# A change to a kernel

A Trainium2 kernel in Tile for eight cores. Each change is traced through the code before it is run; then its result is given, and at the end why.

## The inputs

From the reference program:

~~~python
D_MODEL = 1024
BATCH = 1
SEQ = 1024
DEPTH = 2
N_META = 16
BLK = 128
PAD_LEAD = BLK - N_META
D_MIX = 2 * D_MODEL
N_MIXERS = 4
D_GROUP = D_MIX // N_MIXERS
HEAD_DIM = 64
N_HG = D_GROUP // HEAD_DIM
FOX_HEADS = N_HG
MLA_HEADS = N_HG
MLA_NOPE = HEAD_DIM
MLA_ROPE = 32
MLA_V = HEAD_DIM
MLA_Q_RANK = D_MODEL // 4
MLA_KV_RANK = D_MODEL // 8
DSA_HEADS = N_HG
DSA_KV = 2
IDX_HEADS = 8
IDX_DIM = 64
TOPK_MAX = 256
SWA_HEADS = N_HG
SWA_KV = 2
WINDOW = 128
REL_BUCKETS = 32
REL_MAX_DIST = 128
ROPE_BASE = 10000.0
LN_EPS = 1e-5
RMS_EPS = 1e-6
NEG = -1e30
ALPHA = (2 * DEPTH) ** 0.25
BETA = (8 * DEPTH) ** -0.25
VALUE_COLS = ('a_v', 'c_v', 'd_v')
D_IN = sum(s for _, s in IN_COLS)
kernel_name = 'hymba_fox_mla_dsa_swa_deepnorm'
_drawn_inputs = setup_float32
def setup_float32(seed: int = 0) -> dict:
    key = jax.random.key(0)
    ks = jax.random.split(key, 16)
    f32 = jnp.float32
    col_scale = jnp.asarray(np.concatenate(
        [np.full((s,), BETA if name in VALUE_COLS else 1.0, dtype=np.float32) for name, s in IN_COLS]))
    ukv_scale = jnp.concatenate([jnp.ones((MLA_HEADS, MLA_NOPE), f32),
                                 jnp.full((MLA_HEADS, MLA_V), BETA, f32)], axis=-1).reshape(-1)
    return {
        'x': jax.random.normal(ks[0], (BATCH, SEQ, D_MODEL), f32),
        'meta_tokens': jax.random.normal(ks[1], (N_META, D_MODEL), f32),
        'ln0_g': 1.0 + 0.02 * jax.random.normal(ks[2], (D_MODEL,), f32),
        'ln0_b': 0.02 * jax.random.normal(ks[3], (D_MODEL,), f32),
        'rel_bias': 0.5 * jax.random.normal(ks[4], (REL_BUCKETS, DSA_HEADS + SWA_HEADS), f32),
        'w_in': jax.random.normal(ks[5], (DEPTH, D_MODEL, D_IN), f32) * D_MODEL ** -0.5 * col_scale,
        'b_f': 1.0 + 0.1 * jax.random.normal(ks[6], (DEPTH, FOX_HEADS), f32),
        'mla_gq': 1.0 + 0.02 * jax.random.normal(ks[7], (DEPTH, MLA_Q_RANK), f32),
        'mla_gkv': 1.0 + 0.02 * jax.random.normal(ks[8], (DEPTH, MLA_KV_RANK), f32),
        'w_uq': jax.random.normal(ks[9], (DEPTH, MLA_Q_RANK, MLA_HEADS * (MLA_NOPE + MLA_ROPE)), f32) * MLA_Q_RANK ** -0.5,
        'w_ukv': jax.random.normal(ks[10], (DEPTH, MLA_KV_RANK, MLA_HEADS * (MLA_NOPE + MLA_V)), f32) * MLA_KV_RANK ** -0.5 * ukv_scale,
        'sinks': 0.5 * jax.random.normal(ks[11], (DEPTH, SWA_HEADS), f32),
        'w_out': jax.random.normal(ks[12], (DEPTH, D_MIX, D_MODEL), f32) * D_MIX ** -0.5 * BETA,
        'ln_g': 1.0 + 0.02 * jax.random.normal(ks[13], (DEPTH, D_MODEL), f32),
        'ln_b': 0.02 * jax.random.normal(ks[14], (DEPTH, D_MODEL), f32),
    }
def setup_float32(seed=0):
    import zlib
    import numpy as np
    out = dict(_drawn_inputs(seed))
    spreads = {}
    factors = {'meta_tokens': 8.0,
     'ln0_g': 2.778,
     'ln0_b': 2.973,
     'rel_bias': 8.0,
     'b_f': 8.0,
     'mla_gq': 8.0,
     'mla_gkv': 8.0,
     'w_uq': 6.925,
     'w_ukv': 4.798,
     'sinks': 8.0}
    for name, (base, spread) in spreads.items():
        noise = np.random.default_rng([zlib.crc32(name.encode()), seed]).standard_normal(out[name].shape)
        drawn = base * np.exp(spread * noise) if base else spread * noise
        out[name] = __import__('jax').numpy.asarray(drawn.astype(out[name].dtype))
    for name, factor in factors.items():
        out[name] = (out[name] * factor).astype(out[name].dtype)
    return out
def setup_inputs():
    return {k: jnp.asarray(v).astype(jnp.bfloat16) for k, v in setup_float32(0).items()}
~~~

## The kernel

This version passes the check below. Parts that the changes do not touch are left out, as marked.

~~~python
import math
from contextlib import ExitStack
import numpy as np
import ml_dtypes
import concourse.bass as bass
import concourse.tile as tile
from concourse import mybir
from concourse.kernels.custom_comms.mesh import tile_mesh_allgather_device, tile_mesh_alltoall_device
F32 = mybir.dt.float32
F16 = mybir.dt.float16
BF = mybir.dt.bfloat16
ALU = mybir.AluOpType
ACT = mybir.ActivationFunctionType
AX = mybir.AxisListType.X
GROUPS = [list(range(8))]
NB = 8
TOKS = 130
BIG = 1.0e30
MS = 256.0
NBIS = 14
# ... lines 21 to 71 left out
def kernel(tc: tile.TileContext, ins: dict, outs: list) -> None:
    nc = tc.nc
    pid = nc.sync.partition_id()
    ctx = ExitStack()
    tabs = {k: nc.inline_tensor(v, name="tab_" + k) for k, v in _tables().items()}
    hank = nc.dram_tensor("hankel_rows", [2, 384], F16)
    with ctx:
        cp = ctx.enter_context(tc.tile_pool(name="const", bufs=1))
        wp = ctx.enter_context(tc.tile_pool(name="weights", bufs=1))
        ap_ = ctx.enter_context(tc.tile_pool(name="acts", bufs=1))
        kp = ctx.enter_context(tc.tile_pool(name="work", bufs=1))
        sp = ctx.enter_context(tc.tile_pool(name="small", bufs=2))
        pb = ctx.enter_context(tc.psum_pool(name="psb", bufs=2))
        ps = ctx.enter_context(tc.psum_pool(name="pss", bufs=4))
        _body(tc, nc, pid, ins, outs, tabs, hank, cp, wp, ap_, kp, sp, pb, ps)
def _body(tc, nc, pid, ins, outs, tabs, hank, cp, wp, apool, kp, sp, pb, ps):
    V, S, G, T, Q = nc.vector, nc.scalar, nc.gpsimd, nc.tensor, nc.sync
    def big():
        return pb.tile([128, 1024], F32, name="big", tag="big")
    def sm():
        return ps.tile([128, 512], F32, name="sm", tag="sm")
    def ctile(name, shape, dt):
        return cp.tile(shape, dt, name=name, tag=name)
    x_sb = kp.tile([128, 1024], BF, name="x_sb", tag="rl", bufs=2)
    xm_sb = kp.tile([2, 1024], BF, name="xm_sb", tag="rl", bufs=2)
# ... lines 97 to 109 stand in the diff
    rows = {}
    r0 = 0
    def vec_rows(key, src, n):
        nonlocal r0
        Q.dma_start(out=vraw[r0 : r0 + n, :], in_=src)
        rows[key] = r0
        r0 += n
    vec_rows("ln0_g", ins["ln0_g"][:].rearrange("(c p) -> c p", p=128), 8)
    vec_rows("ln0_b", ins["ln0_b"][:].rearrange("(c p) -> c p", p=128), 8)
    for l in range(2):
        vec_rows(("ln_g", l), ins["ln_g"][l, :].rearrange("(c p) -> c p", p=128), 8)
        vec_rows(("ln_b", l), ins["ln_b"][l, :].rearrange("(c p) -> c p", p=128), 8)
        vec_rows(("gq", l), ins["mla_gq"][l, :].rearrange("(c p) -> c p", p=128), 2)
        vec_rows(("gkv", l), ins["mla_gkv"][l, :].rearrange("(c p) -> c p", p=128), 1)
    for k, dt in [("eye16", F16), ("eyeb", BF), ("flip16", F16), ("causT", BF), ("utri", F32), ("ohcd", BF), ("dmask", F32),
                  ("rope", F32), ("idxmeta", F32), ("iota8", F32), ("halves", F32)]:
        load_const(k, dt)
    eye16, eyeb, flip, causT = C["eye16"], C["eyeb"], C["flip16"], C["causT"]
    idxm = ctile("idxm", [128, 1040], F32)
    Q.dma_start(out=idxm[:, 0:1024], in_=tabs["idxm"][:, bass.ds(1024 - pid * 128, 1024)])
    Q.dma_start(out=idxm[:, 1024:1040], in_=tabs["idxmeta"][:, :])
    rope_own = ctile("rope_own", [32, 2, TOKS], F32)
    for h in range(2):
        Q.dma_start(out=rope_own[:, h, 0:128], in_=tabs["rope"][32 * h : 32 * h + 32, bass.ds(pid * 128, 128)])
        Q.dma_start(out=rope_own[:, h, 128:130], in_=tabs["rope"][32 * h : 32 * h + 32, bass.ds(pid * 2 + 1024, 2)])
    ones32 = ctile("ones32", [128, 128], F32)
# ... lines 136 to 142 stand in the diff
    vraw32 = ctile("vraw32", [54, 128], F32)
    V.tensor_copy(vraw32[:], vraw[:])
    pt = sm()
    T.transpose(pt[:, 0:54], vraw32[:], C["eye32"][0:54, 0:54])
    V.tensor_copy(vecs[:], pt[:, 0:54])
    def vcol(key, c=0):
        r = rows[key] + c
        return vecs[:, r : r + 1]
# ... lines 151 to 157 stand in the diff
    p0 = sm()
    T.matmul(p0[0:1, 0:384], lhsT=relb[:, 1:2], rhs=C["ohcd"][:, 384:768], start=True, stop=True)
    V.tensor_tensor(hrow[:, 1, :], p0[0:1, 0:384], C["dmask"][:], op=ALU.add)
    Q.dma_start(out=hank[:, :].rearrange("(o a) b -> o a b", o=1), in_=hrow[:])
    HK, HM, HMM = [], [], []
    for b in range(2):
        hk = ctile(f"hk{b}", [128, 256], F16)
        Q.dma_start(out=hk[:], in_=bass.AP(hank, b * 384, [[1, 128], [1, 256]]))
        hm = ctile(f"hm{b}", [16, 128], F16)
        Q.dma_start(out=hm[:], in_=bass.AP(hank, b * 384 + 128, [[1, 16], [1, 128]]))
        hmm = ctile(f"hmm{b}", [16, 16], F16)
        Q.dma_start(out=hmm[:], in_=bass.AP(hank, b * 384 + 112, [[1, 16], [1, 16]]))
        HK.append(hk)
        HM.append(hm)
        HMM.append(hmm)
    flipm = flip[0:16, 112:128]
    sraw = ctile("sraw", [1, 4], BF)
    Q.dma_start(out=sraw[:, 0:2], in_=ins["sinks"][:, :].rearrange("l o -> o l"))
    Q.dma_start(out=sraw[:, 2:4], in_=ins["b_f"][:, :].rearrange("l o -> o l"))
    sraw32 = ctile("sraw32", [1, 4], F32)
    V.tensor_copy(sraw32[:], sraw[:])
    sbc = ctile("sbc", [128, 4], F32)
    p0 = sm()
# ... lines 181 to 187 stand in the diff
            G.memset(QK[nm][r:128, :], 0.0)
    G.memset(QK["Qa"][64:66, :], 1.0)
    for nm, r in (("Ka", 96), ("Kc", 64), ("Kd", 64), ("KB2", 96)):
        G.memset(QK[nm][r : r + 2, :], MS)
    for nm in ("Va", "Vc", "Vd", "VB", "VBl"):
        QK[nm] = apool.tile([128, 9, 128], F16, name=nm, tag=nm)
        G.memset(QK[nm][:, :, 64:128], 0.0 if nm == "VBl" else 1.0)
    H = apool.tile([128, 8, TOKS], F32, name="H", tag="H")
    xh = apool.tile([128, 8, TOKS], F16, name="xh", tag="xh")
    xl = apool.tile([128, 8, TOKS], F16, name="xl", tag="xl")
    def split(hi, lo, src):
        V.tensor_copy(hi, src)
        V.tensor_tensor(lo, src, hi, op=ALU.subtract)
    xn = kp.tile([128, 1024], F32, name="xn", tag="sc")
    xnm = kp.tile([2, 1024], F32, name="xnm", tag="tmp")
    for src, dst, n in ((x_sb, xn, 128), (xm_sb, xnm, 2)):
        st = sp.tile([128, 2, 6], F32, name="st", tag="st")
        for h in range(2):
# ... lines 206 to 214 stand in the diff
        T.transpose(p0[:, 0:128], xn[:, 128 * c : 128 * c + 128], C["eye32"][:])
        T.transpose(p0[:, 128:130], xnm[:, 128 * c : 128 * c + 128], C["eye32"][0:2, 0:2])
        V.tensor_scalar(H[:, c, :], p0[:, 0:TOKS], vcol("ln0_g", c), vcol("ln0_b", c), op0=ALU.mult, op1=ALU.add)
    split(xh[:], xl[:], H[:])
    for l in range(2):
        _layer(tc, nc, pid, ins, outs, l, locals())
def _layer(tc, nc, pid, ins, outs, l, E):
    V, S, G, T, Q = nc.vector, nc.scalar, nc.gpsimd, nc.tensor, nc.sync
    cp, wp, apool, kp, sp, pb, ps = (E[k] for k in ("cp", "wp", "apool", "kp", "sp", "pb", "ps"))
    big, sm, split, vcol, C = (E[k] for k in ("big", "sm", "split", "vcol", "C"))
    eye16, eyeb, flip, causT, flipm = (E[k] for k in ("eye16", "eyeb", "flip", "causT", "flipm"))
    HK, HM, HMM, H, xh, xl, sbc, ones32, inv_sqrt = (E[k] for k in ("HK", "HM", "HMM", "H", "xh", "xl", "sbc", "ones32", "inv_sqrt"))
    idxm, rope_own, c256, sinkv = (E[k] for k in ("idxm", "rope_own", "c256", "sinkv"))
    first = l == 0
    w3 = ins["w_in"][l, :, :].rearrange("(k p) n -> p k n", p=128)
    def wtile(name, shape, dt=BF):
        return wp.tile(shape, dt, name=name, tag=name)
    WL = kp.tile([128, 8, 416], BF, name="WL", tag="PT", bufs=2)
# ... lines 233 to 245 stand in the diff
    Q.dma_start(out=WH[:, :, 0:64], in_=w3[:, :, bass.ds(pid * 64 + O_AQ, 64)])
    Q.dma_start(out=WH[:, :, 64:128], in_=w3[:, :, bass.ds(pid * 64 + O_AK, 64)])
    Q.dma_start(out=WH[:, :, 128:192], in_=w3[:, :, bass.ds(pid * 64 + O_CQ, 64)])
    Q.dma_start(out=WH[:, :, 192:256], in_=w3[:, :, bass.ds(grp + O_CK, 64)])
    Q.dma_start(out=WH[:, :, 256:320], in_=w3[:, :, bass.ds(pid * 64 + O_DQ, 64)])
    Q.dma_start(out=WH[:, :, 320:384], in_=w3[:, :, bass.ds(grp + O_DK, 64)])
    Q.dma_start(out=WV[:, :, 0:64], in_=w3[:, :, bass.ds(pid * 64 + O_AV, 64)])
    Q.dma_start(out=WV[:, :, 64:128], in_=w3[:, :, bass.ds(grp + O_CV, 64)])
    Q.dma_start(out=WV[:, :, 128:192], in_=w3[:, :, bass.ds(grp + O_DV, 64)])
    Q.dma_start(out=WV[:, :, 192:193], in_=w3[:, :, bass.ds(pid + O_AF, 1)])
    UQ = wtile("UQ", [128, 2, 128])
    Q.dma_start(out=UQ[:, :, 0:96], in_=ins["w_uq"][l, :, :].rearrange("(k p) n -> p k n", p=128))
    V.tensor_scalar(UQ[:, :, 96:112], UQ[:, :, 80:96], -1.0, None, op0=ALU.mult)
    V.tensor_copy(UQ[:, :, 112:128], UQ[:, :, 64:80])
    UKV = wtile("UKV", [128, 192])
    Q.dma_start(out=UKV[:, 64:192], in_=ins["w_ukv"][l, :, :])
# ... lines 262 to 270 stand in the diff
        t = wp.tile([128, 2, 8, 512], BF, name="WO", tag="wbig", bufs=2)
        for i in range(4):
            Q.dma_start(
                out=t[64 * (i % 2) : 64 * (i % 2) + 64, i // 2, :, :],
                in_=ins["w_out"][l, 512 * i : 512 * i + 512, 512 * hf : 512 * hf + 512].rearrange("(r p) n -> p r n", p=64),
            )
        WO.append(t)
    XA = apool.tile([128, 8, 8, TOKS], F16, name="XA", tag="XA")
    tile_mesh_allgather_device(
        tc, XA[:].rearrange("p r c t -> p r (c t)"), xh[:].rearrange("p c t -> p (c t)"), "R p f -> S p R f", replica_groups=GROUPS
    )
    def own(lhs, M, lo=True):
        p = sm()
        n = 16 if lo else 8
        for i in range(n):
            T.matmul(p[0:M, 0:TOKS], lhsT=lhs(i % 8), rhs=(xh if i < 8 else xl)[:, i % 8, :], start=(i == 0), stop=(i == n - 1))
        return p
    PL = kp.tile([128, 8, TOKS], F16, name="PL", tag="PL")
    for nm, chunks, dim, scl, gk, base in (("q", 2, 256.0, 96.0, "gq", 0), ("kv", 1, 128.0, 1.0, "gkv", 4)):
        raws = []
        pss = sm()
# ... lines 292 to 298 stand in the diff
            T.matmul(pss[:, 0:TOKS], lhsT=ones32[:], rhs=sq[:], start=(c == 0), stop=(c == chunks - 1))
            raws.append(raw)
# ... lines 301 to 333 stand in the diff
    iw = sp.tile([128, 8], F32, name="iw", tag="iw")
    V.tensor_copy(iw[:], p[:, 0:8])
    def fullcols(A, c, j):
        if j < 2:
            return A[:, 4 * j : 4 * j + 4, c, 0:128]
        return A[:, :, c, 128:130]
    def dcols(j):
        return slice(512 * j, 512 * j + 512) if j < 2 else slice(1024, 1040)
    Qt, Kt, Vt = {}, {}, {}
    for i, nm in enumerate("acd"):
        Qt[nm], Kt[nm], Vt[nm] = E["QK"]["Q" + nm], E["QK"]["K" + nm], E["QK"]["V" + nm]
        for j in range(3):
            p = sm()
            n = 512 if j < 2 else 16
            for k in range(8):
                T.matmul(p[:, 0:n], lhsT=WH[:, k, 128 * i : 128 * i + 128], rhs=fullcols(XA, k, j), start=(k == 0), stop=(k == 7))
# ... lines 350 to 361 left out
    for b in range(9):
        p = sm()
        M = 128 if b < 8 else 16
# ... lines 365 to 370 left out
    ab = sp.tile([128, 9], F32, name="ab", tag="ab")
# ... lines 372 to 387 left out
    V.tensor_tensor(ncs[:], tot[:], inc[:], op=ALU.subtract)
    V.tensor_tensor(ncs[:], ncs[:], pcs[:, 0:9], op=ALU.subtract)
    def rows_from_cols(cols, dst, row, meta):
        pair = sp.tile([128, 9, 2], F16, name="pair", tag="pair")
        V.tensor_copy(pair[:, :, 0:1], cols.unsqueeze(2))
        V.tensor_tensor(pair[:, :, 1:2], cols.unsqueeze(2), pair[:, :, 0:1], op=ALU.subtract)
        for j in range(2):
            p = sm()
            for b in range(4):
                T.matmul(p[0:2, 128 * b : 128 * b + 128], lhsT=pair[:, 4 * j + b, :], rhs=eye16[:], start=True, stop=True)
            V.tensor_copy(dst[row : row + 2, 512 * j : 512 * j + 512], p[0:2, :])
        if meta:
            p = sm()
            T.matmul(p[0:2, 0:16], lhsT=pair[0:16, 8, :], rhs=eye16[0:16, 0:16], start=True, stop=True)
            V.tensor_copy(dst[row : row + 2, 1024:1040], p[0:2, 0:16])
    ncs2 = sp.tile([128, 9], F32, name="ncs2", tag="ncs2")
# ... lines 404 to 410 stand in the diff
        p = sm()
# ... lines 412 to 446 stand in the diff
        S.activation(rl[:, 0:1024], b_[:], ACT.Relu)
        S.activation(rl[:, 1024:1040], m_[:, 0:16], ACT.Relu)
        V.scalar_tensor_tensor(sc[:], rl[:], iw[:, h : h + 1], (idxm if h == 0 else sc)[:], op0=ALU.mult, op1=ALU.add)
    bs = sp.tile([128, 16], F32, name="bs", tag="bs")
    mx8 = sp.tile([128, 8], F32, name="mx8", tag="mx8")
    V.max(mx8[:], sc[:])
    tmp = kp.tile([128, 1040], F32, name="tmp", tag="tmp")
    V.scalar_tensor_tensor(tmp[:], idxm[:], -2.0, sc[:], op0=ALU.mult, op1=ALU.add)
    V.tensor_reduce(bs[:, 0:1], tmp[:], AX, ALU.min)
    V.tensor_tensor(bs[:, 1:2], mx8[:, 0:1], bs[:, 0:1], op=ALU.subtract)
# ... lines 457 to 477 stand in the diff
    V.max(mx8[:], tmp[:])
    V.tensor_scalar(cnt[:, 1:2], cnt[:, 0:1], -1.0, 255.0, op0=ALU.mult, op1=ALU.add)
    oh = sp.tile([128, 8], F32, name="oh", tag="oh")
    V.tensor_scalar(oh[:], C["iota8"][:], cnt[:, 1:2], None, op0=ALU.is_equal)
    V.tensor_scalar(oh[:], oh[:], 3.0 * BIG, -3.0 * BIG, op0=ALU.mult, op1=ALU.add)
# ... lines 483 to 495 stand in the diff
        V.memset(mt[:], 0.0)
        pm = sm()
        nmeta = 1 if nm == "d" else 8
        for i in range(8):
            pr = big()
            k0 = 128 * max(0, i - 1) if nm == "d" else 0
            k1 = 128 * (i + 1)
            for bank in range(2):
                a, b = max(k0, 512 * bank), min(k1, 512 * bank + 512)
                if a >= b:
                    continue
                ops = []
                for (kt, qt, n0, n1) in passes1:
                    ops.append((a, b, qt[n0:n1, 128 * i : 128 * i + 128], kt[n0:n1, a:b]))
                if nm == "c":
                    ops.append((a, b, eyeb[:], MA[:, i, a:b]))
# ... lines 512 to 520 left out
            if i < nmeta:
                ops = [(qt[n0:n1, 128 * i : 128 * i + 128], kt[n0:n1, 1024:1040]) for (kt, qt, n0, n1) in passes1]
# ... lines 523 to 526 left out
                for n, (lt, rt) in enumerate(ops):
                    T.matmul(pm[:, 16 * i : 16 * i + 16], lhsT=lt, rhs=rt, start=(n == 0), stop=(n == len(ops) - 1))
        mm = sp.tile([128, 8], F32, name="mm", tag="mm")
        V.reduce_max(mm[:, 0:nmeta], pm[:, 0 : 16 * nmeta].rearrange("p (a b) -> p a b", b=16), AX)
        V.tensor_tensor(mt[:, 0:nmeta], mt[:, 0:nmeta], mm[:, 0:nmeta], op=ALU.max)
        if first:
            pq = sm()
            ops = [(qt[n0:n1, 1024:1040], kt[n0:n1, 1024:1040]) for (kt, qt, n0, n1) in passes1]
            if nm != "d":
                ops.append((causT[0:16, 0:16], eyeb[0:16, 0:16]))
            if hb is not None:
                ops.append((HMM[hb][:], flipm))
            for n, (lt, rt) in enumerate(ops):
                T.matmul(pq[0:16, 0:16], lhsT=lt, rhs=rt, start=(n == 0), stop=(n == len(ops) - 1))
            V.reduce_max(mt[0:16, 8:9], pq[0:16, 0:16], AX)
        if nm == "d":
            V.tensor_scalar(mt[:], mt[:], sbc[:, l : l + 1], None, op0=ALU.max)
# ... lines 544 to 550 stand in the diff
            q0 = 128 * j
            q1 = min(q0 + 256, 1024) if nm == "d" else 1024
            pr = big()
            for bank in range(2):
                a, b = max(q0, 512 * bank), min(q1, 512 * bank + 512)
                if a >= b:
                    continue
                ops = [(a, b, kt[n0:n1, q0 : q0 + 128], qt[n0:n1, a:b]) for (kt, qt, n0, n1) in passes]
                if nm == "c":
                    for i in range(a // 128, b // 128):
                        ops.append((128 * i, 128 * i + 128, MA[:, i, q0 : q0 + 128], eyeb[:]))
                if nm in "ab" and a <= q0 < b:
                    ops.append((q0, q0 + 128, eyeb[:], causT[:]))
# ... lines 564 to 567 left out
                for n, (c0, c1, lt, rt) in enumerate(ops):
                    T.matmul(pr[:, c0:c1], lhsT=lt, rhs=rt, start=(n == 0), stop=(n == len(ops) - 1))
            S.activation(PT[:, o : o + q1 - q0], pr[:, q0:q1], ACT.Exp)
            offs[j] = (o, q0, q1)
            o += q1 - q0
        pr = big()
        mq1 = 128 if nm == "d" else 1024
        for bank in range(2):
            a, b = 512 * bank, min(512 * bank + 512, mq1)
            if a >= b:
                continue
            ops = [(a, b, kt[n0:n1, 1024:1040], qt[n0:n1, a:b]) for (kt, qt, n0, n1) in passes]
            if nm == "c":
                for i in range(a // 128, b // 128):
                    ops.append((128 * i, 128 * i + 128, MA[:, i, 1024:1040], eyeb[:]))
            if hb is not None and bank == 0:
# ... lines 584 to 590 stand in the diff
            if nm != "d":
                ops.append((eyeb[0:16, 0:16], causT[0:16, 0:16]))
            if hb is not None:
# ... lines 594 to 603 stand in the diff
                pe = sm()
                T.matmul(pe[0:1, 0:n], lhsT=c256[mrow : mrow + 2, :], rhs=mdst[mrow : mrow + 2, d], start=True, stop=True)
                S.activation(es[:, d], pe[0:1, 0:n], ACT.Exp, bias=sbc[0:1, l : l + 1])
        for ch in range(3 if first else 2):
            d = dcols(ch)
            n = d.stop - d.start
# ... lines 610 to 623 stand in the diff
                    if a < b:
                        ops.append((a - d.start, b - d.start, v[:, j, :], PT[:, o + a - q0 : o + b - q0]))
            for i, (a, b, lt, rt) in enumerate(ops):
                T.matmul(av[:, a:b], lhsT=lt, rhs=rt, start=(i == 0), stop=(i == len(ops) - 1))
            rec = kp.tile([64, 512], F32, name="rec", tag="rec", bufs=2)
# ... lines 629 to 634 stand in the diff
            r = 4 if ch < 2 else 8
            vw = lambda t: t.rearrange("p (r t) -> p r t", r=r)
            if lo_slot is None:
                V.tensor_tensor(dest(slot, prow), vw(av[0:64, 0:n]), vw(rec[:, 0:n]), op=ALU.mult)
            else:
                of = kp.tile([64, 512], F32, name="of", tag="of")
# ... lines 641 to 711 stand in the diff
        V.tensor_copy(OB[:, 128 * o : 128 * o + 128], p[:, 0:128])
    OA = apool.tile([128, 8, 1024], BF, name="OA", tag="XA")
    tile_mesh_allgather_device(tc, OA[:], OB[:], "R p f -> S p R f", replica_groups=GROUPS)
    Q.dma_start(out=outs[0][0, :, :].rearrange("(r p) n -> p r n", p=128), in_=OA[:])
~~~

## The check

Each version is built for the chip and then run in the instruction-level simulator with its race detector on. The run must end, and the outputs must be finite and agree with the reference within bounds. A version can fail by a data race, a semaphore race, a deadlock, NaN or inf, wrong values, a read of memory that it has not written, or a refusal by the build. The simulator fills memory that was never written with NaN and refuses most reads of bytes that still belong to an earlier tile. Tile gives a tile its slot at its first write; tiles of one tag take their slots in the order in which the code first writes them, while other ready work may be reordered; a deadlock over slots is found when the kernel is built.

## Change 1, to the kernel above

~~~diff
--- before.py
+++ after.py
@@ -97,13 +97,17 @@
     Q.dma_start(out=x_sb[:], in_=ins["x"][0, :, :])
     Q.dma_start(out=xm_sb[:], in_=ins["meta_tokens"][:, :])
     S.preload_act_table_set("natural_log_exp_and_others")
-    def inv_sqrt(dst, src):
+    def inv_sqrt(dst, src, t):
         S.activation(dst, src, ACT.Ln)
         S.activation(dst, dst, ACT.Exp, scale=-0.5)
+        V.scalar_tensor_tensor(t, src, -0.5, dst, op0=ALU.mult, op1=ALU.mult)
+        V.tensor_tensor(t, t, dst, op=ALU.mult)
+        V.scalar_tensor_tensor(dst, t, 1.5, dst, op0=ALU.add, op1=ALU.mult)
     C = {}
     def load_const(k, dt):
         shp = list(tabs[k].shape)
-        C[k] = ctile("c_" + k, shp, dt)
+        tag = {"ohcd": "of", "dmask": "rec"}.get(k)
+        C[k] = kp.tile(shp, dt, name="c_" + k, tag=tag, bufs=2 if tag == "rec" else 1) if tag else ctile("c_" + k, shp, dt)
         Q.dma_start(out=C[k][:], in_=tabs[k][:, :])
     load_const("eye32", F32)
     vraw = ctile("vraw", [54, 128], BF)
@@ -136,7 +140,7 @@
     V.memset(ones32[:], 1.0)
     c256 = ctile("c256", [128, 1], F16)
     V.memset(c256[:], MS)
-    sinkv = ctile("sinkv", [1, 128], F16)
+    sinkv = ctile("sinkv", [64, 128], F16)
     V.memset(sinkv[:], 0.0)
     V.memset(sinkv[:, 64:128], 1.0)
     vecs = ctile("vecs", [128, 54], F32)
@@ -151,7 +155,7 @@
     relb = ctile("relb", [32, 2], BF)
     Q.dma_start(out=relb[:, 0:1], in_=ins["rel_bias"][:, bass.ds(pid, 1)])
     Q.dma_start(out=relb[:, 1:2], in_=ins["rel_bias"][:, bass.ds(pid + 8, 1)])
-    hrow = ctile("hrow", [1, 2, 384], F16)
+    hrow = kp.tile([1, 2, 384], F16, name="hrow", tag="rec", bufs=2)
     p0 = sm()
     T.matmul(p0[0:1, 0:384], lhsT=relb[:, 0:1], rhs=C["ohcd"][:, 0:384], start=True, stop=True)
     V.tensor_copy(hrow[:, 0, :], p0[0:1, 0:384])
@@ -181,7 +185,7 @@
     T.matmul(p0[:, 0:4], lhsT=ones32[0:1, :], rhs=sraw32[:], start=True, stop=True)
     V.tensor_copy(sbc[:], p0[:, 0:4])
     QK = {}
-    for nm in ("Qa", "Ka", "Qc", "Kc", "Qd", "Kd", "QB1", "QB2", "KB1", "KB2"):
+    for nm in ("Qa", "Ka", "Qc", "Kc", "Qd", "Kd", "QB1", "QB2", "KB1", "KB2", "QB31", "KB31", "KBP1"):
         QK[nm] = apool.tile([128, 1040], F16, name=nm, tag=nm)
         r = 96 if nm[1] == "B" else 64
         if nm[-1] != "1":
@@ -206,9 +210,9 @@
             V.bn_stats(st[0:n, h, :], src[0:n, 512 * h : 512 * h + 512])
         mv = sp.tile([128, 2], F32, name="mv", tag="mv")
         V.bn_aggr(mv[0:n, :], st[0:n, :, :])
-        rs = sp.tile([128, 2], F32, name="rs", tag="rs")
+        rs = sp.tile([128, 3], F32, name="rs", tag="rs")
         V.tensor_scalar(rs[0:n, 0:1], mv[0:n, 1:2], 1e-5, None, op0=ALU.add)
-        inv_sqrt(rs[0:n, 1:2], rs[0:n, 0:1])
+        inv_sqrt(rs[0:n, 1:2], rs[0:n, 0:1], rs[0:n, 2:3])
         V.tensor_scalar(dst[0:n, :], src[0:n, :], mv[0:n, 0:1], rs[0:n, 1:2], op0=ALU.subtract, op1=ALU.mult)
     for c in range(8):
         p0 = sm()
@@ -233,13 +237,11 @@
     WI = kp.tile([128, 8, 584], BF, name="WI", tag="PT", bufs=2)
     Q.dma_start(out=WL[:], in_=w3[:, :, O_BCQ : O_BCQ + 416])
     Q.dma_start(out=WI[:], in_=w3[:, :, O_CIQ : O_CIQ + 584])
-    WX = wtile("WX", [128, 8, 256])
+    WX = wtile("WX", [128, 8, 128])
     V.tensor_copy(WX[:, :, 0:64], WI[:, :, 512:576])
-    V.tensor_copy(WX[:, :, 64:128], WI[:, :, 512:576])
-    V.tensor_copy(WX[:, :, 128:192], WI[:, :, 512:576])
-    V.tensor_copy(WX[:, :, 192:224], WL[:, :, 384:416])
-    V.tensor_scalar(WX[:, :, 224:240], WL[:, :, 400:416], -1.0, None, op0=ALU.mult)
-    V.tensor_copy(WX[:, :, 240:256], WL[:, :, 384:400])
+    V.tensor_copy(WX[:, :, 64:96], WL[:, :, 384:416])
+    V.tensor_scalar(WX[:, :, 96:112], WL[:, :, 400:416], -1.0, None, op0=ALU.mult)
+    V.tensor_copy(WX[:, :, 112:128], WL[:, :, 384:400])
     WH = wtile("WH", [128, 8, 6 * 64])
     WV = wtile("WV", [128, 8, 193])
     grp = (pid // 4) * 64
@@ -262,9 +264,10 @@
     V.tensor_copy(UKV[:, 0:64], UKV[:, 64:128])
     WG = []
     for i, (o1, o2) in enumerate(((O_AG, O_BG), (O_CG, O_DG))):
-        t = wp.tile([128, 8, 1024], BF, name="WG", tag="wbig", bufs=2)
-        Q.dma_start(out=t[:, :, 0:512], in_=w3[:, :, o1 : o1 + 512])
-        Q.dma_start(out=t[:, :, 512:1024], in_=w3[:, :, o2 : o2 + 512])
+        t = wp.tile([128, 8, 8, 2, 64], BF, name="WG", tag="wbig", bufs=2)
+        for k in range(8):
+            Q.dma_start(out=t[:, k, :, 0, :], in_=w3[:, k, o1 : o1 + 512].rearrange("p (r d) -> p r d", d=64))
+            Q.dma_start(out=t[:, k, :, 1, :], in_=w3[:, k, o2 : o2 + 512].rearrange("p (r d) -> p r d", d=64))
         WG.append(t)
     WO = []
     for hf in range(2):
@@ -292,7 +295,7 @@
         for c in range(chunks):
             off = 128 * c + (0 if nm == "q" else 256)
             p = own(lambda k: WL[:, k, off : off + 128], 128)
-            raw = kp.tile([128, TOKS], F32, name="raw", tag="raw", bufs=3)
+            raw = kp.tile([128, TOKS], F32, name="raw", tag="raw", bufs=2)
             S.copy(raw[:], p[:, 0:TOKS])
             sq = kp.tile([128, TOKS], F32, name="sq", tag="sq", bufs=2)
             V.tensor_tensor(sq[:], raw[:], raw[:], op=ALU.mult)
@@ -301,33 +304,36 @@
         ms = kp.tile([128, TOKS], F32, name="ms", tag="ms", bufs=2)
         V.tensor_scalar(ms[:], pss[:, 0:TOKS], scl / dim, scl * 1e-6, op0=ALU.mult, op1=ALU.add)
         rstd = kp.tile([128, TOKS], F32, name="rstd", tag="rstd", bufs=2)
-        inv_sqrt(rstd[:], ms[:])
+        nt = kp.tile([128, TOKS], F32, name="nt", tag="sq", bufs=2)
+        inv_sqrt(rstd[:], ms[:], nt[:])
         for c in range(chunks):
             nr = kp.tile([128, TOKS], F32, name="nr", tag="nr", bufs=2)
             V.scalar_tensor_tensor(nr[:], raws[c][:], vcol((gk, l), c), rstd[:], op0=ALU.mult, op1=ALU.mult)
             split(PL[:, base + 2 * c, :], PL[:, base + 2 * c + 1, :], nr[:])
-    p = own(lambda k: WX[:, k, 0:128], 128)
-    S.copy(PL[:, 6, :], p[:, 0:TOKS])
-    p = own(lambda k: WX[:, k, 128:256], 128)
-    V.memset(PL[96:128, 7, :], 0.0)
+    p = own(lambda k: WX[:, k, :], 128)
+    S.copy(PL[0:64, 6, :], p[0:64, 0:TOKS])
+    S.copy(PL[64:128, 6, :], p[0:64, 0:TOKS])
     V.tensor_tensor(PL[0:64, 7, :], p[0:64, 0:TOKS], PL[0:64, 6, :], op=ALU.subtract)
-    t1 = kp.tile([32, TOKS], F32, name="kr1", tag="kr1")
-    t2 = kp.tile([32, TOKS], F32, name="kr2", tag="kr2")
-    V.tensor_tensor(t1[:], p[64:96, 0:TOKS], rope_own[:, 0, :], op=ALU.mult)
-    V.tensor_tensor(t2[:], p[96:128, 0:TOKS], rope_own[:, 1, :], op=ALU.mult)
-    V.tensor_tensor(PL[64:96, 7, :], t1[:], t2[:], op=ALU.add)
+    t1 = kp.tile([128, TOKS], F32, name="kr1", tag="nr", bufs=2)
+    t2 = kp.tile([128, TOKS], F32, name="kr2", tag="nr", bufs=2)
+    V.tensor_tensor(t1[0:32, :], p[64:96, 0:TOKS], rope_own[:, 0, :], op=ALU.mult)
+    V.tensor_tensor(t2[0:32, :], p[96:128, 0:TOKS], rope_own[:, 1, :], op=ALU.mult)
+    V.tensor_tensor(t1[0:32, :], t1[0:32, :], t2[0:32, :], op=ALU.add)
+    V.tensor_copy(PL[64:96, 7, :], t1[0:32, :])
+    V.tensor_tensor(PL[96:128, 7, :], t1[0:32, :], PL[64:96, 7, :], op=ALU.subtract)
     PA = apool.tile([128, 8, 8, TOKS], F16, name="PA", tag="PA")
     tile_mesh_allgather_device(
         tc, PA[:].rearrange("p r c t -> p r (c t)"), PL[:].rearrange("p c t -> p (c t)"), "R p f -> S p R f", replica_groups=GROUPS
     )
     IQ = kp.tile([128, 8, 128], F16, name="IQ", tag="IQ")
     for g in range(4):
-        p = own(lambda k: WI[:, k, 128 * g : 128 + 128 * g], 128)
+        p = own(lambda k: WI[:, k, 128 * g : 128 + 128 * g], 128, first)
         for hh in range(2):
             h = 2 * g + hh
             src = p[64 * hh : 64 * hh + 64, 0:128]
             S.copy(IQ[0:64, h, :], src)
-            V.tensor_tensor(IQ[64:128, h, :], src, IQ[0:64, h, :], op=ALU.subtract)
+            if first:
+                V.tensor_tensor(IQ[64:128, h, :], src, IQ[0:64, h, :], op=ALU.subtract)
     p = sm()
     for i in range(16):
         T.matmul(p[:, 0:8], lhsT=(xh if i < 8 else xl)[:, i % 8, 0:128], rhs=WI[:, i % 8, 576:584], start=(i == 0), stop=(i == 15))
@@ -404,7 +410,7 @@
     V.tensor_copy(ncs2[:, 0:8], ncs[:, 1:9])
     V.tensor_copy(ncs2[:, 8:9], ncs[:, 0:1])
     rows_from_cols(ncs2[:], Kt["a"], 64, True)
-    QB1, QB2, KB1, KB2, VB, VBl = (E["QK"][k] for k in ("QB1", "QB2", "KB1", "KB2", "VB", "VBl"))
+    QB1, QB2, KB1, KB2, VB, VBl, QB3, KB3, KBP = (E["QK"][k] for k in ("QB1", "QB2", "KB1", "KB2", "VB", "VBl", "QB31", "KB31", "KBP1"))
     for j in range(3):
         n = 512 if j < 2 else 16
         d = dcols(j)
@@ -412,35 +418,51 @@
         for i in range(4):
             T.matmul(p[:, 0:n], lhsT=UQ[:, i // 2, :], rhs=fullcols(PA, i, j), start=(i == 0), stop=(i == 3))
         S.copy(QB1[0:64, d], p[0:64, 0:n])
-        S.copy(QB2[0:64, d], p[0:64, 0:n])
+        G.tensor_copy(QB2[0:64, d], QB1[0:64, d])
         V.tensor_tensor(QB1[64:128, d], p[0:64, 0:n], QB1[0:64, d], op=ALU.subtract)
         r1 = kp.tile([64, 512], F32, name="r1", tag="rec", bufs=2)
         r2 = kp.tile([64, 512], F32, name="r2", tag="of")
         V.tensor_tensor(r1[0:32, 0:n], p[64:96, 0:n], C["rope"][0:32, d], op=ALU.mult)
         V.tensor_tensor(r2[0:32, 0:n], p[96:128, 0:n], C["rope"][32:64, d], op=ALU.mult)
-        V.tensor_tensor(QB2[64:96, d], r1[0:32, 0:n], r2[0:32, 0:n], op=ALU.add)
+        V.tensor_tensor(r1[0:32, 0:n], r1[0:32, 0:n], r2[0:32, 0:n], op=ALU.add)
+        V.tensor_copy(QB2[64:96, d], r1[0:32, 0:n])
+        if first:
+            G.tensor_copy(QB3[0:32, d], QB2[64:96, d])
+            V.tensor_tensor(QB3[32:64, d], r1[0:32, 0:n], QB2[64:96, d], op=ALU.subtract)
         p = sm()
         for i in range(2):
             T.matmul(p[:, 0:n], lhsT=UKV[:, 0:128], rhs=fullcols(PA, 4 + i, j), start=(i == 0), stop=(i == 1))
         S.copy(KB1[:, d], p[:, 0:n])
         V.tensor_tensor(KB2[0:64, d], p[0:64, 0:n], KB1[0:64, d], op=ALU.subtract)
-        if j < 2:
-            V.tensor_copy(KB2[64:96, d].rearrange("p (r t) -> p r t", r=4), PA[64:96, 4 * j : 4 * j + 4, 7, 0:128])
-        else:
-            V.tensor_copy(KB2[64:96, d].rearrange("p (r t) -> p r t", r=8), PA[64:96, :, 7, 128:130])
+        G.tensor_copy(KBP[0:64, d], KB1[0:64, d])
+        def pcols(r0):
+            if j < 2:
+                return PA[r0 : r0 + 32, 4 * j : 4 * j + 4, 7, 0:128]
+            return PA[r0 : r0 + 32, :, 7, 128:130]
+        def ocols(t, r0):
+            return t[r0 : r0 + 32, d].rearrange("p (r t) -> p r t", r=4 if j < 2 else 8)
+        G.tensor_copy(ocols(KB2, 64), pcols(64))
+        G.tensor_copy(ocols(KBP, 64), pcols(64))
+        if first:
+            G.tensor_copy(ocols(KB3, 0), pcols(96))
+            G.tensor_copy(ocols(KB3, 32), pcols(64))
     for b in range(9):
         p = sm()
         M = 128 if b < 8 else 16
         for i in range(2):
             T.matmul(p[0:M, 0:64], lhsT=tokblk(PA, 4 + i, b), rhs=UKV[:, 128:192], start=(i == 0), stop=(i == 1))
         S.copy(VB[0:M, b, 0:64], p[0:M, 0:64])
-        V.tensor_tensor(VBl[0:M, b, 0:64], p[0:M, 0:64], VB[0:M, b, 0:64], op=ALU.subtract)
+        if first:
+            V.tensor_tensor(VBl[0:M, b, 0:64], p[0:M, 0:64], VB[0:M, b, 0:64], op=ALU.subtract)
     sc = kp.tile([128, 1040], F32, name="sc", tag="sc")
     for h in range(8):
         b_ = big()
         m_ = sm()
         for j in range(3):
             o = b_[:, dcols(j)] if j < 2 else m_[:, 0:16]
+            if not first:
+                T.matmul(o, lhsT=IQ[0:64, h, :], rhs=fullcols(PA[0:64], 6, j), start=True, stop=True)
+                continue
             T.matmul(o, lhsT=IQ[:, h, :], rhs=fullcols(PA, 6, j), start=True, stop=False)
             T.matmul(o, lhsT=IQ[0:64, h, :], rhs=fullcols(PA[0:64], 7, j), start=False, stop=True)
         rl = kp.tile([128, 1040], F32, name="rl", tag="rl", bufs=2)
@@ -457,21 +479,24 @@
     V.tensor_scalar(bs[:, 2:3], bs[:, 1:2], 1.001, 1e-20, op0=ALU.mult, op1=ALU.add)
     V.scalar_tensor_tensor(bs[:, 3:4], bs[:, 1:2], -0.0005, bs[:, 0:1], op0=ALU.mult, op1=ALU.add)
     ws = sp.tile([128, NBIS + 1], F32, name="ws", tag="ws")
-    V.tensor_scalar(ws[:], C["halves"][:], bs[:, 2:3], None, op0=ALU.mult)
+    V.tensor_scalar(ws[:], C["halves"][:], bs[:, 2:3], -1.0, op0=ALU.mult, op1=ALU.mult)
     mid = sp.tile([128, 1], F32, name="mid", tag="mid")
-    V.tensor_tensor(mid[:], bs[:, 3:4], ws[:, 0:1], op=ALU.add)
-    ge = kp.tile([128, 1040], BF, name="ge", tag="msk")
+    V.tensor_tensor(mid[:], ws[:, 0:1], bs[:, 3:4], op=ALU.subtract)
+    ge = kp.tile([128, 1040], BF, name="ge", tag="ge")
     for it in range(NBIS):
         cnt = sp.tile([128, 2], F32, name="cnt", tag="cnt")
-        V.tensor_scalar(ge[:], sc[:], mid[:], None, op0=ALU.is_ge, op1=ALU.add, accum_out=cnt[:, 0:1])
-        V.tensor_scalar(cnt[:, 1:2], cnt[:, 0:1], 255.5, 0.5, op0=ALU.is_ge, op1=ALU.subtract)
+        S.activation(ge[:], sc[:], ACT.Sign, bias=mid[:], accum_out=cnt[:, 0:1])
+        V.tensor_scalar(cnt[:, 1:2], cnt[:, 0:1], 2.0 * 256 - 1040 - 1.5, 0.5, op0=ALU.is_ge, op1=ALU.subtract)
         nm_ = sp.tile([128, 1], F32, name="mid", tag="mid")
         V.scalar_tensor_tensor(nm_[:], cnt[:, 1:2], ws[:, it : it + 1], mid[:], op0=ALU.mult, op1=ALU.add)
         mid = nm_
+    pm_ = sp.tile([128, 1], F32, name="pm_", tag="pm_")
+    V.tensor_scalar(pm_[:], mid[:], -1.0, None, op0=ALU.mult)
+    mid = pm_
     lo_ = sp.tile([128, 1], F32, name="lo_", tag="lo_")
-    V.tensor_tensor(lo_[:], mid[:], ws[:, NBIS : NBIS + 1], op=ALU.subtract)
+    V.tensor_tensor(lo_[:], mid[:], ws[:, NBIS : NBIS + 1], op=ALU.add)
     hi_ = sp.tile([128, 1], F32, name="hi_", tag="hi_")
-    V.tensor_tensor(hi_[:], mid[:], ws[:, NBIS : NBIS + 1], op=ALU.add)
+    V.tensor_tensor(hi_[:], mid[:], ws[:, NBIS : NBIS + 1], op=ALU.subtract)
     cnt = sp.tile([128, 2], F32, name="cnt", tag="cnt")
     V.tensor_scalar(ge[:], sc[:], hi_[:], None, op0=ALU.is_ge, op1=ALU.add, accum_out=cnt[:, 0:1])
     V.scalar_tensor_tensor(tmp[:], ge[:], -2.0 * BIG, sc[:], op0=ALU.mult, op1=ALU.add)
@@ -483,13 +508,23 @@
     V.tensor_tensor(oh[:], oh[:], mx8[:], op=ALU.add)
     V.reduce_max(bs[:, 4:5], oh[:], AX)
     V.tensor_tensor(lo_[:], lo_[:], bs[:, 4:5], op=ALU.max)
-    msk = kp.tile([128, 1040], BF, name="msk", tag="msk")
+    V.tensor_scalar(bs[:, 5:6], cnt[:, 1:2], 0.0, -BIG, op0=ALU.is_ge, op1=ALU.mult)
+    V.tensor_tensor(bs[:, 5:6], bs[:, 5:6], hi_[:], op=ALU.add)
+    V.tensor_tensor(lo_[:], lo_[:], bs[:, 5:6], op=ALU.max)
+    msk = kp.tile([128, 1040], BF, name="msk", tag="PL")
     V.tensor_scalar(msk[:], sc[:], lo_[:], -BIG, op0=ALU.is_lt, op1=ALU.mult)
     MA = apool.tile([128, 8, 1040], BF, name="MA", tag="XA")
     tile_mesh_allgather_device(tc, MA[:], msk[:], "R p f -> S p R f", replica_groups=GROUPS)
-    OTX = apool.tile([128, 2, 8, 3, TOKS], F16, name="OTX", tag="PA")
-    OT, MX = OTX[:, 0], OTX[:, 1]
-    G.memset(OT[0:64, :, 2, :], 0.0)
+    ns = 2 if first else 1
+    OTX = apool.tile([128, 6, 8, TOKS], F16, name="OTX", tag="PA")
+    OT1 = OTX[:, 0:ns].rearrange("p s r t -> p (s r t)").rearrange("p (r s t) -> p r s t", r=8, s=ns)
+    MX1 = OTX[:, 2 : 2 + ns].rearrange("p s r t -> p (s r t)").rearrange("p (r s t) -> p r s t", r=8, s=ns)
+    OT2, MX2 = OTX[:, 4:5].rearrange("p s r t -> p r s t"), OTX[:, 5:6].rearrange("p s r t -> p r s t")
+    if first:
+        G.memset(OT1[0:64, :, 1, :], 0.0)
+    else:
+        G.memset(OT1[:, :, :, 128:130], 0.0)
+        G.memset(OT2[:, :, :, 128:130], 0.0)
     def attend(nm, passes1, passes, mdst, mrow, vs, slot, prow, lo_slot):
         hb = {"c": 0, "d": 1}.get(nm)
         mt = sp.tile([128, 9], F32, name="mt", tag="mt")
@@ -544,7 +579,7 @@
         V.tensor_scalar(mt[:], mt[:], -1.0 / MS, None, op0=ALU.mult)
         rows_from_cols(mt[:], mdst, mrow, first)
         PT = kp.tile([128, 4608], F16, name="PT", tag="PT", bufs=2)
-        PM = kp.tile([16, 1040], F16, name="PM", tag="PM")
+        PM = kp.tile([64, 1040], F16, name="PM", tag="PM")
         offs = {}
         o = 0
         for j in range(8):
@@ -584,7 +619,7 @@
                 ops.append((0, 128, flipm, HM[hb][:]))
             for n, (c0, c1, lt, rt) in enumerate(ops):
                 T.matmul(pr[0:16, c0:c1], lhsT=lt, rhs=rt, start=(n == 0), stop=(n == len(ops) - 1))
-        S.activation(PM[:, 0:mq1], pr[0:16, 0:mq1], ACT.Exp)
+        S.activation(PM[0:16, 0:mq1], pr[0:16, 0:mq1], ACT.Exp)
         if first:
             pq = sm()
             ops = [(kt[n0:n1, 1024:1040], qt[n0:n1, 1024:1040]) for (kt, qt, n0, n1) in passes]
@@ -594,10 +629,10 @@
                 ops.append((flipm, HMM[hb][:]))
             for n, (lt, rt) in enumerate(ops):
                 T.matmul(pq[0:16, 0:16], lhsT=lt, rhs=rt, start=(n == 0), stop=(n == len(ops) - 1))
-            S.activation(PM[:, 1024:1040], pq[0:16, 0:16], ACT.Exp)
+            S.activation(PM[0:16, 1024:1040], pq[0:16, 0:16], ACT.Exp)
         ncols = 1040 if first else 1024
         if nm == "d":
-            es = kp.tile([1, 1040], F16, name="es", tag="es")
+            es = PM[32:33, :]
             for j in range(3 if first else 2):
                 d = dcols(j)
                 n = d.stop - d.start
@@ -610,14 +645,14 @@
             av = sm()
             ops = []
             if nm == "d":
-                ops.append((0, n, sinkv[:], es[:, d]))
+                ops.append((0, n, sinkv[32:33, :], es[:, d]))
             for v in vs:
                 if ch == 2:
-                    ops.append((0, 16, v[0:16, 8, :], PM[:, 1024:1040]))
+                    ops.append((0, 16, v[0:16, 8, :], PM[0:16, 1024:1040]))
                     continue
                 a, b = max(0, d.start), min(mq1, d.stop)
                 if a < b:
-                    ops.append((a - d.start, b - d.start, v[0:16, 8, :], PM[:, a:b]))
+                    ops.append((a - d.start, b - d.start, v[0:16, 8, :], PM[0:16, a:b]))
                 for j in range(8):
                     o, q0, q1 = offs[j]
                     a, b = max(q0, d.start), min(q1, d.stop)
@@ -629,6 +664,7 @@
             S.activation(rec[:, 0:n], av[64:128, 0:n], ACT.Ln)
             S.activation(rec[:, 0:n], rec[:, 0:n], ACT.Exp, scale=-1.0)
             def dest(sl, pr0):
+                OT = OT1 if nm in "ab" else OT2
                 if ch < 2:
                     return OT[pr0 : pr0 + 64, 4 * ch : 4 * ch + 4, sl, 0:128]
                 return OT[pr0 : pr0 + 64, :, sl, 128:130]
@@ -641,71 +677,90 @@
                 V.tensor_tensor(of[:, 0:n], av[0:64, 0:n], rec[:, 0:n], op=ALU.mult)
                 S.copy(dest(slot, prow), vw(of[:, 0:n]))
                 V.tensor_tensor(dest(lo_slot, prow), vw(of[:, 0:n]), dest(slot, prow), op=ALU.subtract)
+    P3 = [(KB3, QB3, 0, 64)] if first else []
     attend("a", [(Kt["a"], Qt["a"], 0, 66)], [(Kt["a"], Qt["a"], 0, 98)], Qt["a"], 96, [Vt["a"]], 0, 0, None)
-    attend("d", [(Kt["d"], Qt["d"], 0, 64)], [(Kt["d"], Qt["d"], 0, 66)], Qt["d"], 64, [Vt["d"]], 1, 64, None)
-    attend("b", [(KB1, QB1, 0, 128), (KB2, QB2, 0, 96)], [(KB1, QB1, 0, 128), (KB2, QB2, 0, 98)], QB2, 96, [VB, VBl], 0, 64, 2)
-    attend("c", [(Kt["c"], Qt["c"], 0, 64)], [(Kt["c"], Qt["c"], 0, 66)], Qt["c"], 64, [Vt["c"]], 1, 0, None)
-    if not first:
-        G.memset(OT[:, :, :, 128:130], 0.0)
+    attend("d", [(Kt["d"], Qt["d"], 0, 64)], [(Kt["d"], Qt["d"], 0, 66)], Qt["d"], 64, [Vt["d"]], 0, 64, None)
+    attend("b", [(KBP, QB2, 0, 96)], [(KB1, QB1, 0, 128), (KB2, QB2, 0, 98)] + P3, QB2, 96, [VB, VBl] if first else [VB], 0, 64, 1 if first else None)
     tile_mesh_alltoall_device(
-        tc, MX.rearrange("p r s t -> p r (s t)"), OT.rearrange("p r s t -> p r (s t)"), replica_groups=GROUPS
+        tc, MX1.rearrange("p r s t -> p r (s t)"), OT1.rearrange("p r s t -> p r (s t)"), replica_groups=GROUPS
     )
-    SG = [kp.tile([128, 8, TOKS], F32, name="SG", tag="rl", bufs=2) for _ in range(2)]
+    attend("c", [(Kt["c"], Qt["c"], 0, 64)], [(Kt["c"], Qt["c"], 0, 66)], Qt["c"], 64, [Vt["c"]], 0, 0, None)
+    tile_mesh_alltoall_device(
+        tc, MX2.rearrange("p r s t -> p r (s t)"), OT2.rearrange("p r s t -> p r (s t)"), replica_groups=GROUPS
+    )
+    def rgroups():
+        return ((0, 3), (3, 6), (6, 8))
+    SG = [kp.tile([128, 8, TOKS], F32, name="SG0", tag="SG0"), kp.tile([128, 8, TOKS], F16, name="SG1", tag="SG1")]
     for hf in range(2):
-        for r in range(8):
+        n = 16 if hf == 0 and first else 8
+        for r0, r1 in rgroups():
+            w = (r1 - r0) * TOKS
             p = sm()
-            n = 16 if hf == 0 else 8
-            for i in range(n):
-                k = i % 8
-                for bb in range(2):
-                    c0 = 512 * bb + 64 * r
-                    T.matmul(p[64 * bb : 64 * bb + 64, 0:TOKS], lhsT=WG[hf][:, k, c0 : c0 + 64], rhs=(xh if i < 8 else xl)[:, k, :], start=(i == 0), stop=(i == n - 1))
-            th = kp.tile([128, TOKS], F32, name="th", tag="th", bufs=2)
-            V.tensor_scalar(th[:], p[:, 0:TOKS], -80.0, None, op0=ALU.max)
-            S.activation(th[:], th[:], ACT.Exp, scale=-1.0)
-            S.activation(th[:], th[:], ACT.Ln, bias=1.0)
-            S.activation(th[:], th[:], ACT.Exp, scale=-1.0)
-            V.tensor_tensor(SG[hf][:, r, :], th[:], p[:, 0:TOKS], op=ALU.mult)
-    MH = kp.tile([128, 2, 8, TOKS], F16, name="MH", tag="MH")
-    ML = kp.tile([128, 8, TOKS], F16, name="ML", tag="ML")
-    mf = kp.tile([128, 8, TOKS], F32, name="mf", tag="tmp")
-    V.tensor_tensor(mf[:], MX[:, :, 0, :], MX[:, :, 2, :], op=ALU.add)
-    V.tensor_tensor(mf[:], mf[:], SG[0][:], op=ALU.mult)
-    split(MH[:, 0, :, :], ML[:], mf[:])
-    V.tensor_tensor(MH[:, 1, :, :], MX[:, :, 1, :], SG[1][:], op=ALU.mult)
+            for r in range(r0, r1):
+                for i in range(n):
+                    k = i % 8
+                    T.matmul(
+                        p[:, TOKS * (r - r0) : TOKS * (r - r0 + 1)], lhsT=WG[hf][:, k, r].rearrange("p b d -> p (b d)"),
+                        rhs=(xh if i < 8 else xl)[:, k, :], start=(i == 0), stop=(i == n - 1),
+                    )
+            th = kp.tile([128, 3 * TOKS], F32, name="th", tag="th")
+            V.tensor_scalar(th[:, 0:w], p[:, 0:w], -80.0, None, op0=ALU.max)
+            S.activation(th[:, 0:w], th[:, 0:w], ACT.Exp, scale=-1.0)
+            S.activation(th[:, 0:w], th[:, 0:w], ACT.Ln, bias=1.0)
+            S.activation(th[:, 0:w], th[:, 0:w], ACT.Exp, scale=-1.0)
+            V.tensor_tensor(SG[hf][:, r0:r1, :], th[:, 0:w].rearrange("p (r t) -> p r t", t=TOKS), p[:, 0:w].rearrange("p (r t) -> p r t", t=TOKS), op=ALU.mult)
     Z = kp.tile([128, 8, TOKS], F32, name="Z", tag="sc")
-    for o in range(8):
-        p = sm()
-        n = 24 if first else 16
-        for i in range(n):
-            r = i % 8
-            src = (MH[:, 0, r, :], MH[:, 1, r, :], ML[:, r, :])[i // 8]
-            T.matmul(p[:, 0:TOKS], lhsT=WO[o // 4][:, 1 if i // 8 == 1 else 0, r, 128 * (o % 4) : 128 * (o % 4) + 128], rhs=src, start=(i == 0), stop=(i == n - 1))
-        V.scalar_tensor_tensor(Z[:, o, :], H[:, o, :], math.sqrt(2.0), p[:, 0:TOKS], op0=ALU.mult, op1=ALU.add)
+    def wout(srcs, hf, base, scale):
+        for o0, o1 in rgroups():
+            w = (o1 - o0) * TOKS
+            p = sm()
+            for o in range(o0, o1):
+                n = 8 * len(srcs)
+                for i in range(n):
+                    T.matmul(
+                        p[:, TOKS * (o - o0) : TOKS * (o - o0 + 1)], lhsT=WO[o // 4][:, hf, i % 8, 128 * (o % 4) : 128 * (o % 4) + 128],
+                        rhs=srcs[i // 8][:, i % 8, :], start=(i == 0), stop=(i == n - 1),
+                    )
+            V.scalar_tensor_tensor(Z[:, o0:o1, :], base[:, o0:o1, :], scale, p[:, 0:w].rearrange("p (r t) -> p r t", t=TOKS), op0=ALU.mult, op1=ALU.add)
+    MHa = kp.tile([128, 8, TOKS], F16, name="MHa", tag="MHa")
+    if first:
+        MLa = kp.tile([128, 8, TOKS], F16, name="MLa", tag="MLa")
+        mf = kp.tile([128, 8, TOKS], F32, name="mf", tag="tmp")
+        V.tensor_tensor(mf[:], MX1[:, :, 0, :], MX1[:, :, 1, :], op=ALU.add)
+        V.tensor_tensor(mf[:], mf[:], SG[0][:], op=ALU.mult)
+        split(MHa[:], MLa[:], mf[:])
+        wout([MHa, MLa], 0, H, math.sqrt(2.0))
+    else:
+        V.tensor_tensor(MHa[:], MX1[:, :, 0, :], SG[0][:], op=ALU.mult)
+        wout([MHa], 0, H, math.sqrt(2.0))
+    MHc = kp.tile([128, 8, TOKS], F16, name="MHc", tag="IQ")
+    V.tensor_tensor(MHc[:], MX2[:, :, 0, :], SG[1][:], op=ALU.mult)
+    wout([MHc], 1, Z, 1.0)
     def colsum(src):
-        red = kp.tile([128, TOKS], F32, name="red", tag="red", bufs=2)
+        red = kp.tile([128, TOKS], F32, name="red", tag="raw", bufs=2)
         V.tensor_reduce(red[:], src.rearrange("p c t -> p t c"), AX, ALU.add)
         p = sm()
         T.matmul(p[:, 0:TOKS], lhsT=ones32[:], rhs=red[:], start=True, stop=True)
         return p
     p = colsum(Z[:])
-    mu = kp.tile([128, TOKS], F32, name="mu", tag="mu")
+    mu = kp.tile([128, TOKS], F32, name="mu", tag="ms", bufs=2)
     V.tensor_scalar(mu[:], p[:, 0:TOKS], 1.0 / 1024, None, op0=ALU.mult)
     V.tensor_tensor(Z[:], Z[:], mu[:].unsqueeze(1).broadcast_to([128, 8, TOKS]), op=ALU.subtract)
     z2 = kp.tile([128, 8, TOKS], F32, name="z2", tag="tmp")
     S.activation(z2[:], Z[:], ACT.Square)
     p = colsum(z2[:])
-    va = kp.tile([128, TOKS], F32, name="va", tag="va")
+    va = kp.tile([128, TOKS], F32, name="va", tag="ms", bufs=2)
     V.tensor_scalar(va[:], p[:, 0:TOKS], 1.0 / 1024, 1e-5, op0=ALU.mult, op1=ALU.add)
-    rs_ = kp.tile([128, TOKS], F32, name="rs_", tag="rs_")
-    inv_sqrt(rs_[:], va[:])
+    rs_ = kp.tile([128, TOKS], F32, name="rs_", tag="rstd", bufs=2)
+    nt = kp.tile([128, TOKS], F32, name="nt", tag="sq", bufs=2)
+    inv_sqrt(rs_[:], va[:], nt[:])
     V.tensor_tensor(Z[:], Z[:], rs_[:].unsqueeze(1).broadcast_to([128, 8, TOKS]), op=ALU.mult)
     for o in range(8):
         V.tensor_scalar(H[:, o, :], Z[:, o, :], vcol(("ln_g", l), o), vcol(("ln_b", l), o), op0=ALU.mult, op1=ALU.add)
     if first:
         split(xh[:], xl[:], H[:])
         return
-    OB = kp.tile([128, 1024], BF, name="OB", tag="msk")
+    OB = kp.tile([128, 1024], BF, name="OB", tag="PL")
     for o in range(8):
         p = sm()
         T.transpose(p[:, 0:128], H[:, o, 0:128], C["eye32"][:])
~~~

### Trace

1. The hunks in order.
 - `inv_sqrt` gains scratch `t` and a Newton step. `c_ohcd` goes to kp tag "of", `c_dmask` and `hrow` to "rec" (bufs=2).
 - `sinkv` becomes [64,128].
 - `QB31`, `KB31`, `KBP1` are added at 2080 B each; `rs` gets 3 columns.
 - `WX` shrinks to 128 columns; `WG` becomes [128,8,8,2,64] in "wbig".
 - `raw` goes to bufs=2, `nt` uses "sq", `kr1`/`kr2` use "nr"; PL slots 6 and 7 are rewritten.
 - Layer 1 drops the low parts of IQ and VB; Q/K copies move to GpSimd.
 - Bisection uses `ACT.Sign` with a negated threshold; `ge` has its own tag, `msk` and `OB` use "PL".
 - `OTX` is split into OT1/MX1/OT2/MX2 with two all-to-alls.
 - `PM` becomes [64,1040] and `es = PM[32:33, :]`.
 - Gates and output projection run in groups of three; the tail tiles share tags.

2. Newton: t = -0.5·src·dst, then t·dst, then (t+1.5)·dst, which is y(1.5 − 0.5·x·y²). Each call passes a distinct scratch region. Correct.

3. Tags "of" and "rec". `c_ohcd` and `c_dmask` are last read in the `hrow` computation, and `hrow` by the DMA to `hank`. The next users, `r2` and `r1`, come in the layer and wait for those readers. "rec" holds dmask and hrow in two slots; "of" holds only ohcd. No cycle.

4. New Q/K tiles. Names ending in "1" skip the memset, so every read row needs a writer. `passes1` reads KBP 0:96: `KBP[0:64]` comes from KB1 and 64:96 from `pcols(64)`, for j=0,1,2, that is columns 0:512, 512:1024, 1024:1040. P3 reads QB3 and KB3 rows 0:64; QB3 0:32 is q-high and 32:64 q-low, KB3 0:32 is k-low (`PA` rows 96:128) and 32:64 k-high. Both cross terms pair properly, and P3 is used only when `first`. All rows have writers.

5. PL. `WX` columns 64:96 and 96:128 give p rows 64:96 and 96:128 for the rope; the sum goes high to PL 64:96 and low to 96:128. Slot 6 holds the index key's high part twice, matching IQ's high and low halves. Does `V.tensor_tensor(PL[96:128, 7, :], t1[0:32, :], PL[64:96, 7, :], ...)` meet a rule? Its SBUF inputs start at partitions 0 and 64. The Trainium skill's VectorE page names a possible hang and a back-end refusal for differing starts. Tile orders later exposed instructions against the hang. As to refusal, the old "b" head already ran `dest(lo_slot, prow)` from `of` at 0 and `dest(slot, prow)` at 64, and that version was built; so this form gets through. The QB3 subtraction has the same starts.

6. Bisection. Sign sums to 2k−1040 without ties: k=256 gives −528, k=255 gives −530, and the test is ≥ −529.5. One tie at the 256th gives −529, still true. `ws` is negative and `mid` is the negated threshold, so a true test moves mid by −0.5·w, raising the threshold. `pm_` restores the sign, and lo_/hi_ use add and subtract of the negative step. The bs column 5 addition raises lo_ to hi_ only when the count at hi_ is at least 256. Values hold.

7. OTX. 6·8·130·2 = 12480 B, under PA's 16640 B. Layer 0 has ns=2: "a" writes slot 0, the memset covers slot 1 of rows 0:64, "b" writes both slots in rows 64:128. Layer 1 has ns=1 and memsets columns 128:130 of OT1 and OT2; attends fill 0:128. d and c fill OT2 rows 64:128 and 0:64. Both all-to-alls therefore read written bytes, and the MX regions are disjoint from the later OT2 writes.

8. Grouped gates and `wout`. Three groups of 130 columns make 390 fp32, inside a 512-column bank. Each group ends before the next starts, so the bit clear of a later `start=True` loses no partial sum. The last trip is (6,8), w=260. `WO` index hf matches the former 0/1 choice; `WO[o // 4]` changes within group (3,6) correctly.

9. Space. Added about 6240 + 4160 + 2080 + 2080 + 520; removed more: const tiles 4608, WX 2048, MH/ML halves, es, red, mu, va, rs_, msk, raw, kr. The net shrinks.

10. `PM` rows. Head "d" writes rows 0:16 and row 32; readers take `PM[0:16, ...]` and `es[:, d]`. `sinkv[32:33, :]` is written by the memsets. The matmul operands both start at partition 32, so contents and start alignment fit.

11. Which array rows do these matmuls use? For "d", ch=0, `ops[0]` is (0, 512, sinkv[32:33], es): K=1 at partition 32, row tile 32. `ops[1]` is (0, 128, `v[0:16, 8, :]`, `PM[0:16, a:b]`): K=16 at partition 0, row tile 0. Both have M=128 and write `av`, one PSUM bank, columns 0:128 shared. Formerly sinkv and es sat at partition 0, the same row tile. At ch=1, a=512 exceeds mq1=128, so the next op is K=128 and occupies row 32 as well. At ch=2 (layer 0) the pair recurs with 16 columns.

12. Does something order that pair? Both are on TensorE and no semaphore lies between them. The Trainium skill's PSUM page states that different row tiles may not access one bank at the same time, that software must synchronise them, and that overlapping writes raise a collision. The tensor-engine page describes matmuls in different row groups running concurrently, starting about 4 ns apart. Tile gives these two TensorE instructions queue order only, which is enough except across row tiles. A 512-column stream followed directly by a 128-column one therefore overlaps in the same bank and quadrants. Nothing printed closes this.

13. Weighing: the values and written bytes trace through, and the tag orders close. The one open fault is the sink matmul at row tile 32 accumulating with row tile 0 into `av`, met in layer 0's head "d" on every schedule that issues them back to back. Whether the simulator models row-tile concurrency is the remaining doubt. The forecast is a PSUM bank conflict.

Verdict before the run: it fails with a data race (chance of passing: 45 in 100).

### Result

The version failed with a data race.

~~~text
concourse.bass_interp.WorkerRaceCondition: Worker process crashed during simulation: 1 (exit code 1), 2 (exit code 1), 3 (exit code 1), 4 (exit code 1), 5 (exit code 1), 6 (exit code 1), 7 (exit code 1), 8 (exit code 1)
Worker 1 raised bass_rust.PsumBankConflict: PSUM bank conflict (core 0): PE WRITE(sm_1527) and the earlier PE WRITE(sm_1527) both use PSUM bank 5, partitions 0-31, and nothing orders them: the earlier instruction is PE instruction #1107 and engine PE is only synchronized with PE instructions through #1087. PSUM collision: two Tensor Engine matmuls from different row tiles (stationary operands at SBUF partitions 32 and 0, tiling mode 32x128) write the same PSUM bank quadrant (partitions 0-127 and 0-127) without ordering. The PE array runs different row tiles of one tiling mode concurrently; on  [cut]
Prior Instruction I-1528 :  PE Matmult out=[dt.float32@sm_1527_set:[[512, 128], [1, 16]]] in=[dt.float16@PM_1447_set+34304:[[1040, 1], [1, 16]], dt.float16@sinkv_169_set+4096:[[128, 1], [1, 128]]] start_tensor_calc=True stop_tensor_calc=False tile_size=(32, 128) tile_position=(32, 0) ldweights=False  layer=timed_kernel
Current Instruction I-1529 :  PE Matmult out=[dt.float32@sm_1527_set:[[512, 128], [1, 16]]] in=[dt.float16@PM_1447_set+1024:[[1040, 16], [1, 16]], dt.float16@Vd_240_set+1024:[[1152, 16], [1, 128]]] start_tensor_calc=False stop_tensor_calc=True tile_size=(32, 128) tile_position=(0, 0) ldweights=False  layer=timed_kernel
Prior Instruction Traceback:
File "kernel.py", line 86, in kernel
_body(tc, nc, pid, ins, outs, tabs, hank, cp, wp, ap_, kp, sp, pb, ps)
File "kernel.py", line 224, in _body
_layer(tc, nc, pid, ins, outs, l, locals())
File "kernel.py", line 682, in _layer
attend("d", [(Kt["d"], Qt["d"], 0, 64)], [(Kt["d"], Qt["d"], 0, 66)], Qt[
~~~

## Trying a fix

Steps 11 and 12 found this fault. Prior I-1528 multiplies `sinkv` by `es` at tile_position (32, 0); current I-1529 takes `PM` and `Vd` at (0, 0). Both write sm_1527, which is `av`. Both sink operands must start at partition 0, with `es` outside `PM`; "MLa" has room.

~~~diff
--- before.py
+++ after.py
@@ -633,5 +633,5 @@
         ncols = 1040 if first else 1024
         if nm == "d":
-            es = PM[32:33, :]
+            es = kp.tile([1, 1040], F16, name="es", tag="MLa")
             for j in range(3 if first else 2):
                 d = dcols(j)
@@ -646,5 +646,5 @@
             ops = []
             if nm == "d":
-                ops.append((0, n, sinkv[32:33, :], es[:, d]))
+                ops.append((0, n, sinkv[0:1, :], es[:, d]))
             for v in vs:
                 if ch == 2:
~~~

All matmuls into `av` now start at partition 0, as before the change, so no second row tile meets the bank. `es` needs 2080 B, exactly the slot of `MLa`, so no space is added; its first write precedes that of `MLa` in layer 0, and layer 1 waits only for earlier readers. The risk is a fault in the untested later parts: the head "b" passes, the split all-to-alls, the grouped gates or the values. Chance of passing: 77 in 100.

The patched version passed the check.

The pass confirms that the sink matmul at row tile 0 cures the collision in `av`; the patched version was not run on a chip. "Both sink operands must start at partition 0" is too strong: ordering the two writes would also have closed it. The patch gives up sharing `PM`, and layer 1's `es` now waits for the last readers of `MLa`. The extra rows of `PM` and `sinkv` are left without use. Neither edit was tested alone.

## Why change 1 failed

The rule is on the Trainium skill's PSUM page: software must order matmuls of different row tiles of one tiling mode that write one bank quadrant. TensorE queue order alone does not. Before the change `es` and `sinkv` sat at partition 0, so the sink and the K=16 matmul shared a row tile and queue order was enough. A chip would be harmed too: the page measured error 1004 at four or more fp32 columns.

The trace in hindsight. The forecast was right, and steps 11 and 12 decided it.

Step 12 dwelt on the 512-then-128 pair; the reported one is the 16-column pair, which step 11 also listed.

The result settles step 13's doubt: the checker does model row-tile concurrency. The patched version's pass settles step 5 for the build, since its inputs at partitions 0 and 64 remain there. It also bears out that the patched version fits in memory, that its values agree within the bounds and that its slot orders close.

To carry over. When a change moves a small-K matmul's operands to another start partition, check whether its row tile now differs from that of other matmuls that write the same PSUM bank and quadrant, and if so, whether anything beyond TensorE queue order separates them.
